# A change to a kernel

A Trainium2 kernel in raw Bass. Each change is traced through the code before it is run; then its result is given, and at the end why.

## The inputs

From the reference program:

~~~python
D_MODEL = 1024
BATCH = 1
SEQ = 256
DEPTH = 2
N_HEADS = 8
HEAD_DIM = 64
V_HEAD_DIM = 2 * HEAD_DIM
ATTN_QK_W = N_HEADS * 2 * HEAD_DIM
ATTN_V_W = N_HEADS * V_HEAD_DIM
Q_BLOCK = 128
CONV_W = 1024
CONV_K = 3
NUM_BUCKETS = 32
MAX_DISTANCE = 128
FF_DENSE = 2816
N_EXPERTS = 8
TOP_K = 2
FF_EXPERT = 3584
RMS_EPS = 1e-6
IN_W = 2 * ATTN_QK_W + ATTN_V_W + 3 * CONV_W + 2 * D_MODEL
N_DENSE_LAYERS = (DEPTH + 1) // 2
N_MOE_LAYERS = DEPTH // 2
kernel_name = "hybrid_diffattn_shortconv_moe_trunk"
_drawn_inputs = setup_inputs
def setup_inputs(seed: int = 0) -> dict:
    key = jax.random.key(seed)
    ks = jax.random.split(key, 17)
    f32 = jnp.float32
    nrm = lambda k, shape, s: (jax.random.normal(k, shape, f32) * s)
    x = jax.random.normal(ks[0], (BATCH, SEQ, D_MODEL), f32)
    rel_bias = nrm(ks[1], (NUM_BUCKETS, N_HEADS), 0.5)
    mix_norm_g = 1.0 + nrm(ks[2], (DEPTH, D_MODEL), 0.02)
    w_in = nrm(ks[3], (DEPTH, D_MODEL, IN_W), D_MODEL ** -0.5)
    lam_qk = nrm(ks[4], (DEPTH, 4, HEAD_DIM), 0.1)
    subln_g = 1.0 + nrm(ks[5], (DEPTH, V_HEAD_DIM), 0.02)
    conv_w = nrm(ks[6], (DEPTH, CONV_K, CONV_W), CONV_K ** -0.5)
    w_o_attn = nrm(ks[7], (DEPTH, ATTN_V_W, D_MODEL), ATTN_V_W ** -0.5)
    w_o_conv = nrm(ks[8], (DEPTH, CONV_W, D_MODEL), CONV_W ** -0.5)
    w_o = nrm(ks[9], (DEPTH, D_MODEL, D_MODEL), D_MODEL ** -0.5)
    ffn_norm_g = 1.0 + nrm(ks[10], (DEPTH, D_MODEL), 0.02)
    dense_w_gate_up = nrm(ks[11], (N_DENSE_LAYERS, D_MODEL, 2 * FF_DENSE), D_MODEL ** -0.5)
    dense_w_down = nrm(ks[12], (N_DENSE_LAYERS, FF_DENSE, D_MODEL), FF_DENSE ** -0.5)
    router_w = nrm(ks[13], (N_MOE_LAYERS, D_MODEL, N_EXPERTS), D_MODEL ** -0.5)
    expert_w_gate_up = nrm(ks[14], (N_MOE_LAYERS, N_EXPERTS, D_MODEL, 2 * FF_EXPERT), D_MODEL ** -0.5)
    expert_w_down = nrm(ks[15], (N_MOE_LAYERS, N_EXPERTS, FF_EXPERT, D_MODEL), FF_EXPERT ** -0.5)
    final_norm_g = 1.0 + nrm(ks[16], (D_MODEL,), 0.02)
    return {"x": x, "rel_bias": rel_bias, "mix_norm_g": mix_norm_g, "w_in": w_in,
            "lam_qk": lam_qk, "subln_g": subln_g, "conv_w": conv_w,
            "w_o_attn": w_o_attn, "w_o_conv": w_o_conv, "w_o": w_o,
            "ffn_norm_g": ffn_norm_g, "dense_w_gate_up": dense_w_gate_up,
            "dense_w_down": dense_w_down, "router_w": router_w,
            "expert_w_gate_up": expert_w_gate_up, "expert_w_down": expert_w_down,
            "final_norm_g": final_norm_g}
def setup_inputs(seed=0):
    import zlib
    import numpy as np
    out = dict(_drawn_inputs(seed))
    spreads = {}
    factors = {}
    for name, (base, spread) in spreads.items():
        noise = np.random.default_rng([zlib.crc32(name.encode()), seed]).standard_normal(out[name].shape)
        drawn = base * np.exp(spread * noise) if base else spread * noise
        out[name] = __import__('jax').numpy.asarray(drawn.astype(out[name].dtype))
    for name, factor in factors.items():
        out[name] = (out[name] * factor).astype(out[name].dtype)
    return out
~~~

## The kernel

This version passes the check below. Parts that the changes do not touch are left out, as marked.

~~~python
import math
from contextlib import ExitStack
import concourse.bass as bass
from concourse import mybir
P = 128
F32 = mybir.dt.float32
F32R = mybir.dt.float32r
I32 = mybir.dt.int32
ALU = mybir.AluOpType
ACT = mybir.ActivationFunctionType
AX = mybir.AxisListType.X
D = 1024
SEQ = 256
TT = SEQ // P
KC = D // P
# ... lines 16 to 21 left out
FE = 3584
EXPERTS = 8
CHUNK = 512
HALF = 2048
RAW = 6
# ... lines 27 to 29 left out
MSTEPS = FE // CHUNK
# ... lines 31 to 33 left out
NARROW = P // 2
LINE = 384
BIG = 1e30
MIX_HALVES = 44
DENSE_HALVES = 3 * FSTEPS
BLOCK_HALVES = 6 * MSTEPS
CYCLES = BLOCK_HALVES // RAW
MIX0 = (0, MIX_HALVES + DENSE_HALVES)
DENSE0 = MIX_HALVES
MOE0 = 2 * MIX_HALVES + DENSE_HALVES
# ... lines 44 to 73 left out
    uses, last, at, before_it = {b: 0 for b in (4, 5, 6, 7)}, {}, {}, {}
# ... lines 75 to 85 left out
NORM_AT = {0: 0, 1: MIX_HALVES, 2: MIX0[1], 3: MOE0}
# ... lines 87 to 90 left out
def build(nc, x, rel_bias, mix_norm_g, lam_qk, subln_g, conv_w, ffn_norm_g, router_w, final_norm_g,
          mix_slabs, dense_slabs, expert_slabs, bucket_of, out):
    lines = nc.dram_tensor("bias_lines", (HEADS, P, LINE), F32, kind="Internal").ap()
    with ExitStack() as ctx:
# ... lines 95 to 106 left out
        cT_lo = sb("cT_lo", [P, KC * SEQ], F32R)
# ... lines 108 to 127 left out
        before = sb("before", [P, P])
        ones = sb("ones", [P, P])
        iota_1 = sb("iota_1", [P, P])
        zero_r = sb("zero_r", [P, CHUNK], F32R)
# ... lines 132 to 151 left out
        earlier = sb("earlier", [P, EXPERTS, EXPERTS])
# ... lines 153 to 156 left out
        first = sb("first", [P, TT, EXPERTS])
# ... lines 158 to 176 left out
        bank = [ctx.enter_context(nc.psum_tensor(f"bank{b}", [P, CHUNK], F32)) for b in range(8)]
# ... lines 178 to 197 left out
        ffT_hi, ffT_lo = cT_hi[:, 0:CHUNK], cT_lo[:, 0:CHUNK]
        y_hi, y_lo = cT_hi[:, CHUNK:CHUNK + D], cT_lo[:, CHUNK:CHUNK + D]
        pick_r = cT_hi[:, 1536:1792].rearrange("p (t j) -> p t j", t=TT)
        spread_r = cT_hi[:, 1792:2048].rearrange("p (t j) -> p t j", t=TT)
# ... lines 202 to 208 stand in the diff
        silu_T, prod_T = rows[:, 0:SEQ], rows[:, SEQ:2 * SEQ]
        upper, iota_x, fold = wgt[:, 0:P], wgt[:, P:2 * P], wgt[:, 2 * P:2 * P + NARROW]
        col_no = squares[:, :, :].rearrange("p t e -> p (t e)")[:, 0:COLS * 2 * EXPERTS].rearrange(
# ... lines 212 to 218 left out
        landed = [sem(f"landed{i}") for i in range(RAW)]
        early_in = {MOE0 + i: sem(f"early_in{i}") for i in (3, 4)}
        hi_ready, lo_ready, half_used = sem("hi_ready"), sem("lo_ready"), sem("half_used")
# ... lines 222 to 249 left out
        e_silu, e_rows, e_turn, e_hi, e_lo = sem("e_silu"), sem("e_rows"), sem("e_turn"), sem("e_hi"), sem("e_lo")
# ... lines 251 to 255 left out
        col_ready, iota_ready, fold_ready = sem("col_ready"), sem("iota_ready"), sem("fold_ready")
# ... lines 257 to 271 left out
        def load_half(sp, n, src, cyc=0, slot_free=False):
            if n >= RAW and not slot_free:
                sp.wait_ge(lo_ready, n - RAW + 1 + RAW * cyc)
            sp.dma_start(w_raw[:, n % RAW, :], src).then_inc(landed[n % RAW], 16)
# ... lines 276 to 293 left out
        def split_hi(act, n, cyc=0):
# ... lines 295 to 305 left out
        def split_lo(eng, n, cyc=0):
            early = is_opening(n, cyc) and n in early_raw
            eng.wait_ge(hi_ready, n + 1 + RAW * cyc)
            if n >= MOE0 and n % RAW == 4:
                eng.tensor_tensor(in_pair(lo_slot(n)), in_pair(raw_of(n, early)), hi_slot(n),
                                  ALU.subtract).then_inc(lo_ready, 1)
            else:
                eng.tensor_tensor(lo_slot(n), raw_of(n, early), hi_slot(n), ALU.subtract).then_inc(lo_ready, 1)
        def product(pe, dst, hi, lo, whi, wlo, first, last):
            pe.matmul(dst, hi, whi, start=first, stop=False, skip_group_check=True)
            pe.matmul(dst, hi, wlo, start=False, stop=False, skip_group_check=True)
            return pe.matmul(dst, lo, whi, start=False, stop=last, skip_group_check=True)
        def half_parts(n, rows_, c):
            hi, lo = hi_slot(n), lo_slot(n)
# ... lines 320 to 366 left out
        def _(sp):
# ... lines 368 to 397 left out
            load_half(sp, n + DENSE_HALVES - 1, dense_slabs[DENSE_HALVES - 1])
            for s in range(MIX_HALVES):
                load_half(sp, MIX0[1] + s, mixer_source(1, s))
            def stream_expert(e, b, opening=False):
                def gate_up(i, m):
                    return one(expert_slabs, BLOCK_HALVES * e + 6 * m + i)
                def down_rows(i, m):
# ... lines 405 to 413 stand in the diff
                    job_in_bank(sp, 1, ("values", HEADS - 1), 7)
                    load_early(sp, MOE0 + 3, gate_up(3, 0))
                    sp.wait_ge(biased, DEPTH * HEADS)
# ... lines 417 to 438 stand in the diff
            with sp.Fori(1, last + 1) as b:
                e = sp.value_load(ctl_i[0:1, bass.ds(b + 1, 1)], min_val=0, max_val=EXPERTS - 1)
# ... lines 441 to 446 left out
        def _(pool):
# ... lines 448 to 465 left out
            def norm_split(q):
                pool.wait_ge(lo_ready, NORM_AT[q] + 1)
                split_lo(pool, NORM_AT[q] + 1)
# ... lines 469 to 474 left out
            def head_norm(head):
# ... lines 476 to 487 left out
                for t in range(TT):
                    pool.wait_ge(scaled, 2 * head + t + 1)
# ... lines 490 to 498 stand in the diff
                norm_split(2 * layer + 1)
            job_in_bank(pool, DEPTH - 1, ("turn_w", HEADS - 1), 6)
            chain(pool.memset(upper[:, 0:NARROW], 0.0))
            pool.memset(upper[:, NARROW:P], 1.0).then_inc(const_ready, 1)
            for c in range(COLS):
                chain(pool.memset(col_no[:, c, :], float(c)))
            for t in range(TT):
                pool.wait_ge(hr_hi_ready, t + 1)
                pool.tensor_tensor(hr_lo[:, t, :], hrow[:, t, :], hr_hi[:, t, :], ALU.subtract).then_inc(hr_lo_ready, 1)
# ... lines 508 to 570 left out
        def _(act):
            def bias_lines():
                for h in range(HEADS):
                    act.wait_ge(line_ps, h + 1)
                    act.activation(bias[:, h, :], bank[4 + h % 4][:, 0:LINE], ACT.Copy).then_inc(line_sb, 1)
                    if h == 0:
                        act.wait_ge(conv_ps, 1)
                        act.activation(convT[:, :, :, :].rearrange("p l w c -> p (l w c)"),
                                       bank[4][:, LINE:LINE + DEPTH * 3 * KC], ACT.Copy).then_inc(conv_sb, 1)
# ... lines 580 to 585 left out
            def norm_sums(q, t):
                if q == 0:
                    act.wait_ge(x_in[t], 16)
                elif t == 0:
                    act.wait_ge(hrow_ready, 2 * q)
                if q:
                    act.wait_ge(x_new, X_ADDS[q] - 2 * (TT - 1 - t))
                if q or t:
                    act.wait_ge(ss_ready, 2 * q + t)
                act.activation(part[:, :], X[:, t, :], ACT.Square,
                               accum_out=ssq[:, t:t + 1]).then_inc(ss_ready, 1)
            def norm_hi(q, t):
                for g in range(2):
                    act.wait_ge(norm_ps, 4 * q + 2 * t + g + 1)
# ... lines 600 to 611 stand in the diff
                    norm_sums(q, 1)
                norm_hi(q, 1)
# ... lines 614 to 617 left out
            def mixer(layer):
                n0 = MIX0[layer]
                for s in range(MIX_HALVES + 1):
                    if s < MIX_HALVES - 1:
                        split_hi(act, n0 + s + 2)
                    if s == 38 and layer == 1:
                        act.wait_ge(rtr_in, 16)
                        act.activation(rtr_parts[:, :, 0, :], rtr[:, :].rearrange("p (k e) -> p k e", e=EXPERTS),
                                       ACT.Copy).then_inc(rtr_hi_ready, 1)
# ... lines 627 to 642 left out
                    for u in range(UNITS):
# ... lines 644 to 649 left out
                        if kind != "cc":
                            act.wait_ge(half_used, n0 + s)
# ... lines 652 to 723 left out
            def dense():
                def silu(m):
                    for t in range(TT):
                        act.wait_ge(d_rows, 2 * m + 1)
                        act.activation(tok_c(part)[:, t, 0:FFW], bank[t][:, 0:FFW], ACT.Silu).then_inc(d_silu, 1)
                def turn_hi(m):
                    act.wait_ge(d_turn, m + 1)
                    act.activation(ffT_hi, bank[2][:, :], ACT.Copy).then_inc(d_hi, 1)
                n0 = DENSE0
                split_hi(act, n0 + 2)
                act.wait_ge(half_used, n0 + 2)
                silu(0)
                split_hi(act, n0 + 3)
                with act.Fori(0, (FSTEPS - 1) // 2) as it:
                    for i in range(2):
# ... lines 739 to 744 left out
                        act.wait_ge(half_used, n + 2 + RAW * it)
                        silu(m)
                turn_hi(FSTEPS - 1)
            def experts():
                act.wait_ge(hrow_ready, 8)
                for t in range(TT):
                    act.activation(hr_hi[:, t, :], hrow[:, t, :], ACT.Copy).then_inc(hr_hi_ready, 1)
# ... lines 752 to 755 left out
                act.activation(places[:, :, :].rearrange("p a e -> p (a e)"), bank[5][:, 0:3 * EXPERTS],
                               ACT.Copy).then_inc(places_out, 1)
                split_hi(act, MOE0 + 3)
                def gathered(g, i, two=False):
                    act.wait_ge(gather_ps, 4 * g + i + 1)
                    b, lo = (6, 0) if i == 0 else (3, NARROW)
                    if two:
                        act.activation(xg_two[:, 0:4, lo:lo + NARROW], bank_quads(b)[:, :, lo:lo + NARROW],
                                       ACT.Copy).then_inc(xg_act, 1)
                    else:
                        act.activation((xg_hi if i == 0 else xg_lo)[:, 0:CHUNK], bank[b][:, :],
                                       ACT.Copy).then_inc(xg_act, 1)
                def take_y(b):
                    act.wait_ge(half_used, MOE0 + BLOCK_HALVES * b)
                    act.wait_ge(spread_ready, 2 * b)
# ... lines 771 to 785 stand in the diff
                    act.activation(up_raw, bank[1][:, :], ACT.Copy).then_inc(e_rows, 1)
# ... lines 787 to 878 stand in the diff
                for i in (4, 5):
                    split_hi(act, MOE0 + i)
                wide_block(0, opening=True, next_narrow=True)
                act.wait_ge(route_ready, 1)
                last = act.value_load(ctl_i[0:1, 0:1], min_val=EXPERTS - 1, max_val=EXPERTS - 1 + SLOTS)
                with act.Fori(0, 2) as i:
# ... lines 885 to 905 left out
            act.wait_ge(e_rows, MSTEPS * EXPERTS)
# ... lines 907 to 911 left out
        def _(dve):
# ... lines 913 to 933 left out
            def add_sums(q, t):
                if t == 0:
                    dve.wait_ge(sum_ps, q)
                else:
                    dve.wait_ge(half_used, NORM_AT[q])
                for hf in range(2):
                    b = 4 + 2 * t + hf if q == 2 else 2 * hf + t
                    cols = slice(CHUNK * hf, CHUNK * (hf + 1))
                    dve.tensor_tensor(X[:, t, cols], X[:, t, cols], bank[b][:, :], ALU.add).then_inc(x_new, 1)
            def norm_lo(q, t):
                for g in range(2):
                    dve.wait_ge(hT_hi_ready, 4 * q + 2 * t + g + 1)
                    dve.tensor_tensor(k_tok(hT_lo)[:, 4 * g:4 * g + 4, P * t:P * t + P],
                                      bank_quads(NORM_BANK[q] + 2 * t + g),
# ... lines 948 to 953 stand in the diff
                if q:
                    add_sums(q, 1)
                    norm_lo(q, 0)
                norm_rows(q, 1)
                if q == 0:
                    split_lo(dve, 0)
                    norm_lo(q, 0)
                norm_lo(q, 1)
                dve.wait_ge(lo_ready, NORM_AT[q] + 2)
            def mixer(layer):
                n0 = MIX0[layer]
                for s in range(MIX_HALVES + 1):
# ... lines 966 to 983 left out
                    if s == 38 and layer == 1:
                        dve.wait_ge(rtr_hi_ready, 1)
                        dve.tensor_tensor(rtr_parts[:, :, 1, :], rtr[:, :].rearrange("p (k e) -> p k e", e=EXPERTS),
                                          rtr_parts[:, :, 0, :], ALU.subtract).then_inc(rtr_lo_ready, 1)
                    for u in range(UNITS):
# ... lines 989 to 994 left out
                        cols = slice(CHUNK * i, CHUNK * (i + 1))
# ... lines 996 to 1074 left out
                def gated(m):
                    for t in range(TT):
                        dve.wait_ge(d_silu, 2 * m + t + 1)
                        if t == 0:
                            dve.wait_ge(d_lo, m + 1)
                        dve.tensor_tensor(tok_c(rows)[:, t, 0:FFW], bank[t][:, FFW:2 * FFW], tok_c(part)[:, t, 0:FFW],
                                          ALU.mult).then_inc(d_rows, 1)
                def turn_lo(m):
                    dve.wait_ge(d_hi, m + 1)
                    dve.tensor_tensor(ffT_lo, bank[2][:, :], ffT_hi, ALU.subtract).then_inc(d_lo, 1)
# ... lines 1085 to 1098 left out
            def route():
# ... lines 1100 to 1149 left out
                dve.tensor_tensor(fold[:, :], ident[:, 0:NARROW], ident[:, NARROW:P], ALU.add).then_inc(fold_ready, 1)
            def experts():
# ... lines 1152 to 1168 left out
                def gathered(g, i, two=False):
                    dve.wait_ge(gather_ps, 4 * g + i + 1)
                    b, lo = (7, 0) if i == 1 else (6, NARROW)
                    if two:
                        dve.tensor_copy(xg_two[:, 4:KC, lo:lo + NARROW],
                                        bank_quads(b)[:, :, lo:lo + NARROW]).then_inc(xg_dve, 1)
                    else:
                        dve.tensor_copy((xg_hi if i == 1 else xg_lo)[:, CHUNK:D], bank[b][:, :]).then_inc(xg_dve, 1)
                def take_y(b):
                    for hf in range(2):
                        dve.wait_ge(y_hi_ready, 2 * b + hf + 1)
                        dve.scalar_tensor_tensor(out=y_lo[:, CHUNK * hf:CHUNK * (hf + 1)], in0=bank[4 + hf][:, :],
                                                 scalar=gate[:, 0:1], in1=y_hi[:, CHUNK * hf:CHUNK * (hf + 1)],
                                                 op0=ALU.mult, op1=ALU.subtract).then_inc(y_lo_ready, 1)
                def add_scattered(b, i):
                    t, hf = i // 2, i % 2
                    dve.wait_ge(scatter_ps, 4 * b + i + 1)
                    dve.tensor_tensor(X[:, t, CHUNK * hf:CHUNK * (hf + 1)], X[:, t, CHUNK * hf:CHUNK * (hf + 1)],
                                      bank[(6, 7, 3, 6)[i]][:, :], ALU.add).then_inc(x_add, 1)
                def gated(b, m):
# ... lines 1189 to 1206 stand in the diff
                def next_pick(b):
                    dve.wait_ge(route_ready, 1)
                    dve.wait_ge(spread_ps, b + 1)
                    make_pick(b + 1)
# ... lines 1211 to 1242 stand in the diff
                    c = CYCLES * b
                    if closing:
# ... lines 1245 to 1289 stand in the diff
                for i in (4, 5):
                    split_lo(dve, MOE0 + i)
                wide_block(0, opening=True, next_narrow=True)
                dve.wait_ge(route_ready, 1)
                last = dve.value_load(ctl_i[0:1, 0:1], min_val=EXPERTS - 1, max_val=EXPERTS - 1 + SLOTS)
                with dve.Fori(0, 2) as i:
# ... lines 1296 to 1341 left out
        def _(pe):
# ... lines 1343 to 1362 left out
            def mixer(layer):
                n0 = MIX0[layer]
                def half(s, tiles, chunks=range(4)):
                    u, hf = unit_of(s)
                    hi, lo = {"conv": (k_tok(cT_hi), k_tok(cT_lo)),
                              "attn": (k_tok(aT_hi), k_tok(aT_lo))}.get(UNIT[u][0], (k_tok(hT_hi), k_tok(hT_lo)))
                    pe.wait_ge(lo_ready, n0 + s + 1)
                    for t in tiles:
                        for c in chunks:
                            k = 4 * hf + c
                            whi, wlo = half_parts(n0 + s, 4, c)
# ... lines 1374 to 1461 left out
            def dense():
# ... lines 1463 to 1482 left out
                def gate_up(n, cyc):
                    for hf in range(2):
                        pe.wait_ge(lo_ready, n + hf + 1 + RAW * cyc)
                        for t in range(TT):
                            ins = tile_half(n, hf, t)
                        ins.then_inc(half_used, 1)
# ... lines 1489 to 1495 left out
                def down(n, cyc, m, closing=False):
                    pe.wait_ge(lo_ready, n + 1 + RAW * cyc)
                    pe.wait_ge(d_lo, m + 2)
                    for t in range(TT):
                        for j in range(2):
                            whi, wlo = half_parts(n, 2, j)
                            at = slice(SEQ * j + P * t, SEQ * j + P * t + P)
                            for hf in range(2):
                                cols = slice(CHUNK * hf, CHUNK * (hf + 1))
# ... lines 1505 to 1520 left out
            def experts():
                pe.wait_ge(rtr_lo_ready, 1)
                hi, lo = k_tok(hT_hi), k_tok(hT_lo)
                for t in range(TT):
                    norm_turn(3, t)
                    pe.wait_ge(hT_lo_ready, 12 + 2 * (t + 1))
                    for k in range(KC):
                        at = slice(P * t, P * t + P)
# ... lines 1529 to 1552 left out
                def up_half(n, cyc, b, hf, two=False):
                    pe.wait_ge(lo_ready, n + hf + 1 + RAW * cyc)
                    for c in range(4):
                        k = 4 * hf + c
                        whi, wlo = half_parts(n + hf, 4, c)
                        at = slice(P * k, P * k + P)
                        if two:
                            ins = both_parts(bank[b][:, :], xg_two[:, k, :], whi, wlo, k == 0, k == KC - 1)
                        else:
                            ins = product(pe, bank[b][:, :], xg_hi[:, at], xg_lo[:, at], whi, wlo, k == 0, k == KC - 1)
                    ins.then_inc(half_used, 1)
                def up(n, cyc, b, two=False):
                    for hf in range(2):
                        up_half(n, cyc, b, hf, two)
                def both_parts(dst, x, whi, wlo, first, last):
                    pe.matmul(dst, x, whi, start=first, stop=False, skip_group_check=True)
# ... lines 1569 to 1587 stand in the diff
                        for j in range(2):
                            whi, wlo = half_parts(n + i, 2, j)
# ... lines 1590 to 1601 stand in the diff
                    bk = (6, 7, 3, 6)[i]
                    if i == 3:
                        pe.wait_ge(x_add, 4 * b + 1)
                    cols = slice(CHUNK * hf, CHUNK * (hf + 1))
                    pe.matmul(bank[bk][:, :], spread_r[:, t, :], y_hi[:, cols], start=True, stop=False)
                    pe.matmul(bank[bk][:, :], spread_r[:, t, :], y_lo[:, cols], start=False,
# ... lines 1608 to 1620 left out
                def block(b, two=False, opening=False, closing=False):
                    c = CYCLES * b
                    turned = fold_turn if two else turn
                    pe.wait_ge(xg_act, 2 * b + 2)
                    pe.wait_ge(xg_dve, 2 * b + 2)
                    if closing:
                        pe.wait_ge(xg_both, 1)
# ... lines 1628 to 1636 stand in the diff
                        pe.wait_ge(y_lo_ready, 2 * b)
                        for i in range(3):
                            scatter(b, i)
                    up(MOE0 + 6, c, 1, two)
# ... lines 1641 to 1665 stand in the diff
                block(5, two=True)
                with pe.Fori(6, last) as b:
                    block(b)
                block(last, two=True, closing=True)
# ... lines 1670 to 1696 left out
    both = np.concatenate([w[:, c0:c0 + n], w[:, ff + c0:ff + c0 + n]], axis=1)
# ... lines 1698 to 1700 left out
def weight_slabs(w_in, w_o_attn, w_o_conv, w_o, dense_w_gate_up, dense_w_down, expert_w_gate_up, expert_w_down):
    import numpy as np
    mix = np.empty((DEPTH, MIX_HALVES, P, HALF), np.float32)
    for layer in range(DEPTH):
# ... lines 1705 to 1717 left out
    for e in range(EXPERTS):
        for m in range(MSTEPS):
            at = BLOCK_HALVES * e + 6 * m
# ... lines 1721 to 1744 left out
~~~

## The check

Each version is built for the chip and then run in the instruction-level simulator with its race detector on. The run must end, and the outputs must be finite and agree with the reference within bounds. A version can fail by a data race, a semaphore race, a deadlock, NaN or inf, wrong values, a read of memory that it has not written, or a refusal by the build. The simulator fills memory that was never written with NaN and refuses most reads of bytes that still belong to an earlier tile.

## Change 1, to the kernel above

~~~diff
--- before.py
+++ after.py
@@ -202,7 +202,8 @@
         pick = prob[:, 0, 0:256].rearrange("p (t j) -> p t j", t=TT)
         xg_hi, xg_lo = hT_hi[:, 0:D], hT_lo[:, 0:D]
         hr_hi, hr_lo = tok_d(aT_hi), tok_d(aT_lo)
-        ffT_two = ffT_hi.rearrange("p (j s) -> p j s", s=P)
+        ff_hi, ff_lo = (ffT_hi, zero_r[:, :]), (ffT_lo, cT_lo[:, CHUNK + D:2 * CHUNK + D])
+        ff_two = [hi.rearrange("p (j s) -> p j s", s=P) for hi in ff_hi]
         xg_two = xg_hi.rearrange("p (k s) -> p k s", s=P)
         xg_lo_k = xg_lo.rearrange("p (k s) -> p k s", s=P)
         gate_raw, up_raw = part[:, 0:CHUNK], part[:, CHUNK:2 * CHUNK]
@@ -405,9 +406,9 @@
                     return one(expert_slabs, BLOCK_HALVES * e + 6 * m + 4 + i)
                 def load_step(m, cyc):
                     for i in range(4):
-                        load_half(sp, MOE0 + 4 + i, gate_up(i, m), cyc)
+                        load_half(sp, MOE0 + 8 + i, gate_up(i, m), cyc)
                     for i in range(2):
-                        load_half(sp, MOE0 + 8 + i, down_rows(i, m - 1), cyc)
+                        load_half(sp, MOE0 + 12 + i, down_rows(i, m - 2), cyc)
                 for i in range(3):
                     load_half(sp, MOE0 + i, gate_up(i, 0), CYCLES * b)
                 if opening:
@@ -417,22 +418,21 @@
                     load_early(sp, MOE0 + 4, gate_up(0, 1))
                     for i in range(1, 4):
                         load_half(sp, MOE0 + 4 + i, gate_up(i, 1))
-                    load_half(sp, MOE0 + 8, down_rows(0, 0))
-                    load_half(sp, MOE0 + 9, down_rows(1, 0), slot_free=True)
-                    load_half(sp, MOE0 + 10, gate_up(0, 2), slot_free=True)
-                    load_half(sp, MOE0 + 11, gate_up(1, 2))
-                    for i in range(2, 4):
-                        load_half(sp, MOE0 + 10 + i, gate_up(i, 2))
+                    for i in range(4):
+                        load_half(sp, MOE0 + 8 + i, gate_up(i, 2), slot_free=i in (1, 2))
                     for i in range(2):
-                        load_half(sp, MOE0 + 14 + i, down_rows(i, 1))
+                        load_half(sp, MOE0 + 12 + i, down_rows(i, 0))
                     with sp.Fori(3, MSTEPS) as m:
-                        load_step(m, m - 1)
+                        load_step(m, m - 2)
                 else:
                     load_half(sp, MOE0 + 3, gate_up(3, 0), CYCLES * b)
-                    with sp.Fori(1, MSTEPS) as m:
-                        load_step(m, CYCLES * b + m - 1)
-                for i in range(2):
-                    load_half(sp, MOE0 + BLOCK_HALVES - 2 + i, down_rows(i, MSTEPS - 1), CYCLES * b)
+                    for i in range(4):
+                        load_half(sp, MOE0 + 4 + i, gate_up(i, 1), CYCLES * b)
+                    with sp.Fori(2, MSTEPS) as m:
+                        load_step(m, CYCLES * b + m - 2)
+                for k in range(2):
+                    for i in range(2):
+                        load_half(sp, MOE0 + BLOCK_HALVES - 4 + 2 * k + i, down_rows(i, MSTEPS - 2 + k), CYCLES * b)
             stream_expert(0, 0, opening=True)
             sp.wait_ge(route_ready, 1)
             last = sp.value_load(ctl_i[0:1, 0:1], min_val=EXPERTS - 1, max_val=EXPERTS - 1 + SLOTS)
@@ -490,9 +490,7 @@
                     pool.tensor_tensor(arow[:, t, :], arow[:, t, :], gsub[:, head // HEADS, :],
                                        ALU.mult).then_inc(arow_ready, 1)
             for layer in range(DEPTH):
-                if layer:
-                    norm_split(2)
-                else:
+                if layer == 0:
                     pool.wait_ge(gsub_ready, 1)
                 for h in range(HEADS):
                     head_norm(HEADS * layer + h)
@@ -600,12 +598,17 @@
                     act.activation(k_tok(hT_hi)[:, 4 * g:4 * g + 4, P * t:P * t + P],
                                    bank_quads(NORM_BANK[q] + 2 * t + g), ACT.Copy).then_inc(hT_hi_ready, 1)
             def norm(q):
+                if q == 2:
+                    split_hi(act, NORM_AT[q] + 1)
                 norm_sums(q, 0)
                 if q == 0:
                     norm_sums(q, 1)
                     split_hi(act, 0)
                     norm_hi(q, 0)
                     split_hi(act, 1)
+                elif q == 2:
+                    norm_hi(q, 0)
+                    norm_sums(q, 1)
                 else:
                     split_hi(act, NORM_AT[q] + 1)
                     norm_hi(q, 0)
@@ -771,15 +774,17 @@
                     for hf in range(2):
                         act.activation(y_hi[:, CHUNK * hf:CHUNK * (hf + 1)], bank[4 + hf][:, :], ACT.Copy,
                                        scale=gate[:, 0:1]).then_inc(y_hi_ready, 1)
-                def silu(b, m):
+                def silu(b, m, at):
+                    act.wait_ge(half_used, at)
                     act.wait_ge(e_rows, MSTEPS * b + m + 1)
                     act.activation(part[:, 0:CHUNK], bank[0][:, :], ACT.Silu).then_inc(e_silu, 1)
-                def turn_hi(b, m):
+                def turn_hi(b, m, par):
                     act.wait_ge(e_turn, MSTEPS * b + m + 1)
-                    act.activation(ffT_hi, bank[2][:, :], ACT.Copy).then_inc(e_hi, 1)
+                    act.activation(ff_hi[par], bank[2][:, :], ACT.Copy).then_inc(e_hi, 1)
                 def take_gate(b, m, at):
                     act.wait_ge(half_used, at)
                     act.wait_ge(e_rows, MSTEPS * b + m + 1)
+                    act.wait_ge(e_turn, MSTEPS * b + m)
                     act.activation(gate_raw, bank[0][:, :], ACT.Copy).then_inc(e_silu, 1)
                 def take_up(at):
                     act.wait_ge(half_used, at)
@@ -787,92 +792,98 @@
                 def fold_silu(b, m):
                     act.wait_ge(e_turn, MSTEPS * b + m + 1)
                     act.activation(silu_T, bank[2][:, 0:SEQ], ACT.Silu).then_inc(f_silu, 1)
-                def fold_hi(i2, m):
+                def fold_hi(i2, m, par):
                     act.wait_ge(f_prod, MSTEPS * i2 + m + 1)
-                    act.activation(ffT_two[:, :, 0:NARROW], prod_T.rearrange("p (j s) -> p j s", s=NARROW),
+                    act.activation(ff_two[par][:, :, 0:NARROW], prod_T.rearrange("p (j s) -> p j s", s=NARROW),
                                    ACT.Copy).then_inc(e_hi, 1)
-                def begin(b):
-                    c = CYCLES * b
-                    split_hi(act, MOE0 + 4, c)
-                    take_y(b)
-                    split_hi(act, MOE0 + 5, c)
                 def spread_out(b):
                     act.wait_ge(spread_ps, b + 1)
                     act.activation(spread_r, bank[7][:, 0:SEQ].rearrange("p (t j) -> p t j", t=TT),
                                    ACT.Copy).then_inc(spread_ready, 1)
                     act.activation(gate[:, :], bank[7][:, SEQ:SEQ + 1], ACT.Copy).then_inc(spread_ready, 1)
-                def wide_silu(b, m):
-                    act.wait_ge(half_used, MOE0 + 2 + RAW * (CYCLES * b + m))
-                    silu(b, m)
+                def begin(b, c):
+                    split_hi(act, MOE0 + 3, c)
+                    split_hi(act, MOE0 + 4, c)
+                    take_y(b)
+                    split_hi(act, MOE0 + 5, c)
                 def wide_block(b, opening=False, next_narrow=False):
                     c = CYCLES * b
                     if not opening:
-                        begin(b)
-                    for i in (6, 7, 8):
+                        begin(b, c)
+                    split_hi(act, MOE0 + 6, c)
+                    silu(b, 0, MOE0 + 2 + RAW * c)
+                    for i in range(7, 11):
                         split_hi(act, MOE0 + i, c)
-                    act.wait_ge(half_used, MOE0 + 4 + BLOCK_HALVES * b)
-                    silu(b, 0)
-                    split_hi(act, MOE0 + 9, c)
-                    turn_hi(b, 0)
-                    def step(m, m1=False):
-                        cm = c + m
-                        for i in (4, 5, 6):
-                            split_hi(act, MOE0 + i, cm)
-                        wide_silu(b, m)
-                        for i in (7, 8):
-                            split_hi(act, MOE0 + i, cm)
-                        if m1:
-                            spread_out(b)
-                        split_hi(act, MOE0 + 9, cm)
-                        turn_hi(b, m)
-                    step(1, m1=True)
-                    with act.Fori(2, MSTEPS) as m:
-                        step(m)
+                    silu(b, 1, MOE0 + 6 + RAW * c)
+                    split_hi(act, MOE0 + 11, c)
+                    turn_hi(b, 0, 0)
+                    for i in range(12, 15):
+                        split_hi(act, MOE0 + i, c)
+                    spread_out(b)
+                    with act.Fori(0, 2) as it:
+                        for j in range(2):
+                            cm = c + 2 * it + j
+                            m = 2 * it + 2 + j
+                            silu(b, m, MOE0 + 10 + RAW * cm)
+                            split_hi(act, MOE0 + 15, cm)
+                            turn_hi(b, m - 1, (j + 1) % 2)
+                            for i in range(16, 21):
+                                split_hi(act, MOE0 + i, cm)
+                    silu(b, MSTEPS - 1, MOE0 + 34 + RAW * c)
+                    split_hi(act, MOE0 + 39, c)
+                    turn_hi(b, MSTEPS - 2, 1)
+                    for i in range(40, 44):
+                        split_hi(act, MOE0 + i, c)
+                    turn_hi(b, MSTEPS - 1, 0)
+                    split_hi(act, MOE0 + 44, c)
                     for i in (0, 2):
                         gathered(b + 1, i, next_narrow)
                 def narrow_block(b, i2, closing=False):
                     c = CYCLES * b
-                    begin(b)
+                    begin(b, c)
                     split_hi(act, MOE0 + 6, c)
+                    take_gate(b, 0, MOE0 + 2 + RAW * c)
                     split_hi(act, MOE0 + 7, c)
-                    take_gate(b, 0, MOE0 + 2 + BLOCK_HALVES * b)
                     split_hi(act, MOE0 + 8, c)
-                    take_up(MOE0 + 4 + BLOCK_HALVES * b)
-                    split_hi(act, MOE0 + 9, c)
-                    def step(m, m1=False, ahead=True):
-                        cm = c + m
-                        split_hi(act, MOE0 + 4, cm)
-                        if m1:
-                            fold_silu(b, 0)
-                        else:
-                            fold_hi(i2, m - 1)
-                        split_hi(act, MOE0 + 5, cm)
-                        if m1:
-                            fold_hi(i2, 0)
-                        take_gate(b, m, MOE0 + RAW * cm)
-                        if ahead:
-                            split_hi(act, MOE0 + 6, cm)
-                        take_up(MOE0 + 2 + RAW * cm)
-                        if ahead:
-                            split_hi(act, MOE0 + 7, cm)
-                            split_hi(act, MOE0 + 8, cm)
-                        if m1:
-                            spread_out(b)
-                        if ahead:
-                            split_hi(act, MOE0 + 9, cm)
-                        fold_silu(b, m)
-                    step(1, m1=True)
-                    if closing:
-                        with act.Fori(2, MSTEPS - 1) as m:
-                            step(m)
-                        step(MSTEPS - 1, ahead=False)
-                    else:
-                        with act.Fori(2, MSTEPS) as m:
-                            step(m)
-                        gathered(b + 1, 0)
-                    fold_hi(i2, MSTEPS - 1)
+                    take_up(MOE0 + 4 + RAW * c)
+                    for i in range(9, 12):
+                        split_hi(act, MOE0 + i, c)
+                    fold_silu(b, 0)
+                    take_gate(b, 1, MOE0 + 6 + RAW * c)
+                    split_hi(act, MOE0 + 12, c)
+                    fold_hi(i2, 0, 0)
+                    take_up(MOE0 + 8 + RAW * c)
+                    split_hi(act, MOE0 + 13, c)
+                    split_hi(act, MOE0 + 14, c)
+                    spread_out(b)
+                    split_hi(act, MOE0 + 15, c)
+                    with act.Fori(0, 2) as it:
+                        for j in range(2):
+                            cm = c + 2 * it + j
+                            m = 2 * it + 2 + j
+                            fold_silu(b, m - 1)
+                            take_gate(b, m, MOE0 + 10 + RAW * cm)
+                            split_hi(act, MOE0 + 16, cm)
+                            fold_hi(i2, m - 1, (j + 1) % 2)
+                            take_up(MOE0 + 12 + RAW * cm)
+                            for i in range(17, 22):
+                                split_hi(act, MOE0 + i, cm)
+                    fold_silu(b, MSTEPS - 2)
+                    take_gate(b, MSTEPS - 1, MOE0 + 34 + RAW * c)
+                    split_hi(act, MOE0 + 40, c)
+                    fold_hi(i2, MSTEPS - 2, 1)
+                    take_up(MOE0 + 36 + RAW * c)
+                    split_hi(act, MOE0 + 41, c)
                     if not closing:
-                        gathered(b + 1, 2)
+                        split_hi(act, MOE0 + 42, c)
+                        split_hi(act, MOE0 + 43, c)
+                    fold_silu(b, MSTEPS - 1)
+                    if not closing:
+                        split_hi(act, MOE0 + 44, c)
+                    fold_hi(i2, MSTEPS - 1, 0)
+                    if not closing:
+                        for i in (0, 2):
+                            gathered(b + 1, i)
                 act.wait_ge(moe_init, 1)
                 for i in (0, 2):
                     gathered(0, i)
@@ -948,6 +959,8 @@
                                       k_tok(hT_hi)[:, 4 * g:4 * g + 4, P * t:P * t + P],
                                       ALU.subtract).then_inc(hT_lo_ready, 1)
             def norm(q):
+                if q == 2:
+                    split_lo(dve, NORM_AT[q] + 1)
                 if q:
                     add_sums(q, 0)
                 norm_rows(q, 0)
@@ -1189,18 +1202,18 @@
                     dve.wait_ge(e_silu, MSTEPS * b + m + 1)
                     dve.wait_ge(e_lo, MSTEPS * b + m + 1)
                     dve.tensor_tensor(rows[:, 0:CHUNK], bank[1][:, :], part[:, 0:CHUNK], ALU.mult).then_inc(e_rows, 1)
-                def turn_lo(b, m):
+                def turn_lo(b, m, par):
                     dve.wait_ge(e_hi, MSTEPS * b + m + 1)
-                    dve.tensor_tensor(ffT_lo, bank[2][:, :], ffT_hi, ALU.subtract).then_inc(e_lo, 1)
+                    dve.tensor_tensor(ff_lo[par], bank[2][:, :], ff_hi[par], ALU.subtract).then_inc(e_lo, 1)
                 def fold_prod(b, i2, m):
                     dve.wait_ge(f_silu, MSTEPS * i2 + m + 1)
                     dve.tensor_tensor(prod_T, bank[2][:, SEQ:2 * SEQ], silu_T, ALU.mult).then_inc(f_prod, 1)
-                def fold_lo(b, m):
+                def fold_lo(b, m, par):
                     dve.wait_ge(e_hi, MSTEPS * b + m + 1)
-                    dve.tensor_tensor(ffT_two[:, :, NARROW:P], prod_T.rearrange("p (j s) -> p j s", s=NARROW),
-                                      ffT_two[:, :, 0:NARROW], ALU.subtract).then_inc(e_lo, 1)
-                def begin(b):
-                    c = CYCLES * b
+                    dve.tensor_tensor(ff_two[par][:, :, NARROW:P], prod_T.rearrange("p (j s) -> p j s", s=NARROW),
+                                      ff_two[par][:, :, 0:NARROW], ALU.subtract).then_inc(e_lo, 1)
+                def begin(b, c):
+                    split_lo(dve, MOE0 + 3, c)
                     split_lo(dve, MOE0 + 4, c)
                     take_y(b)
                     split_lo(dve, MOE0 + 5, c)
@@ -1211,32 +1224,40 @@
                 def wide_block(b, opening=False, next_narrow=False):
                     c = CYCLES * b
                     if not opening:
-                        begin(b)
-                    for i in (6, 7, 8):
+                        begin(b, c)
+                    for i in range(6, 9):
                         split_lo(dve, MOE0 + i, c)
                     gated(b, 0)
-                    split_lo(dve, MOE0 + 9, c)
-                    turn_lo(b, 0)
-                    def step(m, m1=False):
-                        cm = c + m
-                        split_lo(dve, MOE0 + 4, cm)
-                        split_lo(dve, MOE0 + 5, cm)
-                        if m1 and not opening:
-                            for i in range(3):
-                                add_scattered(b, i)
-                        split_lo(dve, MOE0 + 6, cm)
-                        gated(b, m)
-                        split_lo(dve, MOE0 + 7, cm)
-                        if m1 and not opening:
-                            add_scattered(b, 3)
-                        split_lo(dve, MOE0 + 8, cm)
-                        if m1:
-                            next_pick(b)
-                        split_lo(dve, MOE0 + 9, cm)
-                        turn_lo(b, m)
-                    step(1, m1=True)
-                    with dve.Fori(2, MSTEPS) as m:
-                        step(m)
+                    for i in range(9, 12):
+                        split_lo(dve, MOE0 + i, c)
+                    turn_lo(b, 0, 0)
+                    if not opening:
+                        for i in range(3):
+                            add_scattered(b, i)
+                    split_lo(dve, MOE0 + 12, c)
+                    gated(b, 1)
+                    split_lo(dve, MOE0 + 13, c)
+                    if not opening:
+                        add_scattered(b, 3)
+                    split_lo(dve, MOE0 + 14, c)
+                    next_pick(b)
+                    split_lo(dve, MOE0 + 15, c)
+                    with dve.Fori(0, 2) as it:
+                        for j in range(2):
+                            cm = c + 2 * it + j
+                            m = 2 * it + 2 + j
+                            turn_lo(b, m - 1, (j + 1) % 2)
+                            split_lo(dve, MOE0 + 16, cm)
+                            gated(b, m)
+                            for i in range(17, 22):
+                                split_lo(dve, MOE0 + i, cm)
+                    turn_lo(b, MSTEPS - 2, 1)
+                    split_lo(dve, MOE0 + 40, c)
+                    gated(b, MSTEPS - 1)
+                    for i in range(41, 44):
+                        split_lo(dve, MOE0 + i, c)
+                    turn_lo(b, MSTEPS - 1, 0)
+                    split_lo(dve, MOE0 + 44, c)
                     for i in (1, 3):
                         gathered(b + 1, i, next_narrow)
                 def narrow_block(b, i2, closing=False):
@@ -1245,45 +1266,43 @@
                         dve.wait_ge(xg_act, 2 * b + 2)
                         dve.wait_ge(xg_dve, 2 * b + 2)
                         dve.tensor_copy(xg_two[:, :, NARROW:P], xg_lo_k[:, :, NARROW:P]).then_inc(xg_both, 1)
-                    begin(b)
-                    for i in (6, 7, 8, 9):
+                    begin(b, c)
+                    for i in range(6, 12):
                         split_lo(dve, MOE0 + i, c)
-                    def step(m, m1=False, ahead=True):
-                        cm = c + m
-                        split_lo(dve, MOE0 + 4, cm)
-                        if m1:
-                            fold_prod(b, i2, 0)
-                        else:
-                            fold_lo(b, m - 1)
-                        split_lo(dve, MOE0 + 5, cm)
-                        if m1:
-                            fold_lo(b, 0)
-                            for i in range(3):
-                                add_scattered(b, i)
-                        if ahead:
-                            for i in (6, 7):
+                    fold_prod(b, i2, 0)
+                    for i in range(3):
+                        add_scattered(b, i)
+                    split_lo(dve, MOE0 + 12, c)
+                    fold_lo(b, 0, 0)
+                    split_lo(dve, MOE0 + 13, c)
+                    add_scattered(b, 3)
+                    split_lo(dve, MOE0 + 14, c)
+                    if not closing:
+                        next_pick(b)
+                    split_lo(dve, MOE0 + 15, c)
+                    with dve.Fori(0, 2) as it:
+                        for j in range(2):
+                            cm = c + 2 * it + j
+                            m = 2 * it + 2 + j
+                            fold_prod(b, i2, m - 1)
+                            split_lo(dve, MOE0 + 16, cm)
+                            fold_lo(b, m - 1, (j + 1) % 2)
+                            for i in range(17, 22):
                                 split_lo(dve, MOE0 + i, cm)
-                        if m1:
-                            add_scattered(b, 3)
-                        if ahead:
-                            split_lo(dve, MOE0 + 8, cm)
-                        if m1 and not closing:
-                            next_pick(b)
-                        if ahead:
-                            split_lo(dve, MOE0 + 9, cm)
-                        fold_prod(b, i2, m)
-                    step(1, m1=True)
-                    if closing:
-                        with dve.Fori(2, MSTEPS - 1) as m:
-                            step(m)
-                        step(MSTEPS - 1, ahead=False)
-                    else:
-                        with dve.Fori(2, MSTEPS) as m:
-                            step(m)
-                        gathered(b + 1, 1)
-                    fold_lo(b, MSTEPS - 1)
+                    fold_prod(b, i2, MSTEPS - 2)
+                    split_lo(dve, MOE0 + 40, c)
+                    fold_lo(b, MSTEPS - 2, 1)
+                    split_lo(dve, MOE0 + 41, c)
                     if not closing:
-                        gathered(b + 1, 3)
+                        split_lo(dve, MOE0 + 42, c)
+                        split_lo(dve, MOE0 + 43, c)
+                    fold_prod(b, i2, MSTEPS - 1)
+                    if not closing:
+                        split_lo(dve, MOE0 + 44, c)
+                    fold_lo(b, MSTEPS - 1, 0)
+                    if not closing:
+                        for i in (1, 3):
+                            gathered(b + 1, i)
                 make_pick(0, rest_only=True)
                 for i in (1, 3):
                     gathered(0, i)
@@ -1569,19 +1588,21 @@
                     return pe.matmul(dst, x, wlo, start=False, stop=last, skip_group_check=True)
                 def turn(b, m):
                     pe.wait_ge(e_rows, MSTEPS * b + m + 2)
+                    pe.wait_ge(e_lo, MSTEPS * b + m + 1)
                     for j in range(4):
                         ins = pe.transpose(bank[2][:, P * j:P * j + P], rows[:, P * j:P * j + P], ident[:, :])
                     ins.then_inc(e_turn, 1)
                 def fold_turn(b, m):
                     pe.wait_ge(e_silu, MSTEPS * b + m + 1)
                     pe.wait_ge(e_rows, MSTEPS * b + m + 2)
+                    pe.wait_ge(e_lo, MSTEPS * b + m + 1)
                     for i, raw in enumerate((gate_raw, up_raw)):
                         for j in range(4):
                             at = SEQ * i + NARROW * j
                             ins = pe.matmul(bank[2][:, at:at + NARROW], raw[:, P * j:P * j + P], fold[:, :],
                                             start=True, stop=True, skip_group_check=True)
                     ins.then_inc(e_turn, 1)
-                def down(n, cyc, b, m, two=False, first=False):
+                def down(n, cyc, b, m, par, two=False, first=False):
                     pe.wait_ge(e_lo, MSTEPS * b + m + 2)
                     for i in range(2):
                         pe.wait_ge(lo_ready, n + i + 1 + RAW * cyc)
@@ -1590,12 +1611,13 @@
                             at = slice(P * (2 * i + j), P * (2 * i + j) + P)
                             for hf in range(2):
                                 cols = slice(CHUNK * hf, CHUNK * (hf + 1))
+                                start = first and i + j == 0
                                 if two:
-                                    ins = both_parts(bank[4 + hf][:, :], ffT_hi[:, at], whi[:, cols], wlo[:, cols],
-                                                     first and i + j == 0, False)
+                                    ins = both_parts(bank[4 + hf][:, :], ff_hi[par][:, at], whi[:, cols], wlo[:, cols],
+                                                     start, False)
                                 else:
-                                    ins = product(pe, bank[4 + hf][:, :], ffT_hi[:, at], ffT_lo[:, at],
-                                                  whi[:, cols], wlo[:, cols], first and i + j == 0, False)
+                                    ins = product(pe, bank[4 + hf][:, :], ff_hi[par][:, at], ff_lo[par][:, at],
+                                                  whi[:, cols], wlo[:, cols], start, False)
                         ins.then_inc(half_used, 1)
                 def scatter(b, i):
                     t, hf = i // 2, i % 2
@@ -1628,9 +1650,8 @@
                     up(MOE0, c, 0, two)
                     up(MOE0 + 2, c, 1, two)
                     pe.wait_ge(e_silu, MSTEPS * b + 1)
-                    up_half(MOE0 + 4, c, 0, 0, two)
+                    up(MOE0 + 4, c, 0, two)
                     turned(b, 0)
-                    up_half(MOE0 + 4, c, 0, 1, two)
                     if opening:
                         pe.wait_ge(places_out, 1)
                     else:
@@ -1641,25 +1662,29 @@
                     if not opening:
                         scatter(b, 3)
                     spread(b, opening)
-                    down(MOE0 + 8, c, b, 0, two, first=True)
-                    turned(b, 1)
-                    with pe.Fori(2, MSTEPS) as m:
-                        cm = c + m - 1
-                        up(MOE0 + 4, cm, 0, two)
-                        up(MOE0 + 6, cm, 1, two)
-                        down(MOE0 + 8, cm, b, m - 1, two)
-                        turned(b, m)
+                    def step(n, m, cyc, par, first=False):
+                        pe.wait_ge(e_silu, MSTEPS * b + m)
+                        up(n, cyc, 0, two)
+                        turned(b, m - 1)
+                        up(n + 2, cyc, 1, two)
+                        down(n + 4, cyc, b, m - 2, par, two, first)
+                    step(MOE0 + 8, 2, c, 0, first=True)
+                    with pe.Fori(0, 2) as it:
+                        for j in range(2):
+                            step(MOE0 + 14 + 6 * j, 2 * it + 3 + j, c + 2 * it, (j + 1) % 2)
+                    turned(b, MSTEPS - 1)
                     if not closing:
                         pe.wait_ge(spread_ready, 2 * b + 2)
                         if not opening:
                             pe.wait_ge(x_add, 4 * b + 4)
                         gather(b + 1)
-                    down(MOE0 + BLOCK_HALVES - 2, c, b, MSTEPS - 1, two)
-                pe.wait_ge(fold_ready, 1)
+                    down(MOE0 + BLOCK_HALVES - 4, c, b, MSTEPS - 2, 1, two)
+                    down(MOE0 + BLOCK_HALVES - 2, c, b, MSTEPS - 1, 0, two)
                 gather(0)
                 block(0, opening=True)
                 pe.wait_ge(route_ready, 1)
                 last = pe.value_load(ctl_i[0:1, 0:1], min_val=EXPERTS - 1, max_val=EXPERTS - 1 + SLOTS)
+                pe.wait_ge(fold_ready, 1)
                 with pe.Fori(0, 2) as i:
                     block(2 * i + 1, two=True)
                     block(2 * i + 2)
~~~

### Trace

1. Hunks in diff order.
 - Views: `ff_hi` and `ff_lo` become two-deep; parity 1 lives in `zero_r` and `cT_lo[:, 1536:2048]`.
 - SP: expert halves are reordered so that down rows trail gate/up by two steps.
 - Pool: `norm_split(2)` goes. ACT `norm(2)` issues `split_hi` of half `NORM_AT[2]+1` first, and DVE `norm(2)` now does its `split_lo`.
 - ACT experts: `silu`, `turn_hi`, `take_gate`, `fold_hi` and both block bodies are rewritten (semaphores `half_used`, `e_rows`, `e_turn`, `e_hi`).
 - DVE experts: the mirror of that (`e_lo`, `f_prod`, `x_add`).
 - PE: `turn` and `fold_turn` wait on `e_lo`; `down` takes a parity; a new `step`; `gather` now stands before two downs; the `fold_ready` wait moves.

2. Load numbering. MSTEPS is 3584/512 = 7, BLOCK_HALVES 42, CYCLES 7. `load_step(m, m-2)` puts gate/up m at 8+6(m-2): m=2 gives 8..11 with down 0 at 12,13; m=3 gives 14..17 with down 1 at 18,19; m=6 gives 32..35 with down 4 at 36,37. The tail gives 38..41 for downs 5 and 6. PE `step(MOE0 + 14 + 6 * j, 2 * it + 3 + j, c + 2 * it, ...)` gives starts 14, 20, 26, 32 for m=3..6, with downs at 18, 24, 30, 36. They agree. In the opening, `slot_free=i in (1, 2)` marks 9 and 10, the same two halves as before.

3. norm(2). NORM_AT[2] is 77. ACT issues `split_hi` 78 before `norm_sums(2, 0)`. DVE issues `split_lo` 78 before `add_sums(2, 0)`; its wait on `hi_ready` does not depend on anything DVE does later in norm. All `lo_ready` increments around 78 now come from DVE, in order, and `dve.wait_ge(lo_ready, NORM_AT[q] + 2)` still holds. Half 77's `split_lo` is in lines left out.

4. Two-deep ff. Could `turn_hi(m)` overwrite the parity that `down(m-2)` still reads? `turn_hi` waits `e_turn` for `turned(m)`, which PE issues in step m+1, after `down(m-2)` in step m. The Trainium skill's TensorE page states that matmuls complete in program order, so this closes. Parities match: ACT/DVE use `(j + 1) % 2` for m-1 = 1,2,3,4; PE uses 1,0,1,0 for downs 1..4, then 1 and 0 for 5 and 6. Other uses of `zero_r` are in lines left out.

5. Banks 0, 1, 2. `up(n, 0)` of step m waits `e_silu` 7b+m, so the bank 0 reader of m-1 is done. `turned(m-1)` waits `e_rows` 7b+m+1, so bank 1's reader is done before `up(n + 2, 1)`. Bank 2 is guarded by the added `e_lo` wait (turn_lo of the previous step). In narrow blocks `take_gate` waits `e_turn` 7b+m, so `fold_turn(m-1)` has finished with `gate_raw` and `up_raw`. All ordered.

6. How many hi/lo slots exist? `hi_slot(n)` and `lo_slot(n)` take no cycle, and the previous loops (`Fori(2, MSTEPS)` around `step(m)`) advance six halves per trip on the same n. So the slot count divides 6. The previous DVE split half 45 (MOE0+9 at cm=6) before `turn_lo(b, 6)`, and PE used halves 40 and 41 only after that. A count of 1, 2 or 3 would then have 45 replacing a half not yet used (44, 43 or 42). The count is therefore 6: half 45 replaces 39, which was used by then. The same reasoning says that half 44 occupies the slot of half 38. The body of `split_hi` is left out, but it has to wait until half 38 is used, `half_used >= MOE0 + 39`, or it would race with PE.

7. Start of a wide block under six slots. ACT: 7..10 need `half_used` up to 5; `silu(1)` waits 6, and PE reaches 8 (halves 0..7) once `turned(0)` has `gated(0)`. Hi 12 needs 7. Middle trip, it=0 j=1: hi 21 needs 16, and PE reaches 20 before it needs more. No stall.

8. End of block 0 (c=0), first trip through the tail. PE: `step(MOE0 + 32, 6, ...)` uses 32..35, then `down(36)` uses 36 and 37, leaving `half_used` at MOE0+38. Then `turned(b, MSTEPS - 1)`, then `gather(b + 1)`, and only afterwards `down(MOE0 + BLOCK_HALVES - 4, ...)`, which uses half 38.
 ACT: `silu(b, 6)`, hi 39, `turn_hi(5)`, hi 40..43 (43 needs 38, met), `turn_hi(6)`, then `split_hi(act, MOE0 + 44, c)`, which needs 39. That is not met until PE passes the gather. After it come `gathered(b + 1, 0)` and `(b + 1, 2)`.

9. Can PE pass the gather without ACT? `gathered` shows the banks. ACT reads `(6, 0) if i == 0` at `gather_ps` 4g+1; DVE reads `(6, NARROW)` for i=3 at 4g+4. Both are whole-bank copies in a wide gather (`bank[b][:, :]`). So piece 3 overwrites bank 6 after piece 0, and PE must not write it until ACT has copied piece 0 (`xg_act`). The body of `gather` is left out, yet without such a wait the passing version would lose piece 0 or collide on the bank.
 So PE waits in piece 3 for ACT's `gathered(1, 0)`; ACT stands in front of it at hi 44; hi 44 waits for half 38; half 38 is used by PE after the gather. DVE stands at `split_lo(dve, MOE0 + 44, c)`, waiting on `hi_ready`. SP stalls behind `lo_ready`. This is a closed cycle.

10. Did the old order have it? Before, the gather came with `half_used` at 40, and hi 45 needed exactly 40, so ACT got through. Moving two more halves (38, 39) behind the gather lowered the count by two, while the splits ahead of `gathered` fell by only one (45 to 44). The narrow block has the same shape: hi 44 stands before `fold_hi(6)` and `gathered(b + 1, 0)`.

11. The rest, briefly. `fold_ready` is still waited on before the first narrow block. `begin` now splits 3, 4 and 5, following 44, which is the next block's half 2: continuous. The closing block stops at 41 and gathers nothing, so it has no such cycle.

12. Weighing. Loads, parities and bank guards hold. The cycle in steps 8 and 9 is met on every schedule at the end of block 0, before any output is written. It rests on the six slots deduced in step 6 and on bank 6's reuse. Were `split_hi` not to wait, the result would be a race on the slot of half 38 instead, which is less likely. The forecast is a deadlock among ACT, PE and DVE.

Verdict before the run: it deadlocks (chance of passing: 7 in 100).

### Result

The version failed with a data race.

~~~text
PsumBankConflict: PSUM bank conflict (core 0): DVE READ(bank1) and the earlier PE WRITE(bank1) both use PSUM bank 1, partitions 0-31, and nothing orders them: the earlier instruction is PE instruction #3494 and engine DVE is only synchronized with PE instructions through #3482.
Prior Instruction I-9844 :  PE Matmult out=[dt.float32@bank1_set:[[512, 128], [1, 512]]] in=[dt.float32r@hT_set+3584:[[4096, 128], [1, 512]], dt.float32r@hT_set+2944:[[4096, 128], [1, 128]]] start_tensor_calc=False stop_tensor_calc=True tile_size=(128, 128) tile_position=(0, 0)  update:S[half_used]++1
Current Instruction I-5191 : DVE TensorTensor wait:S[e_lo]>=1 out=[dt.float32@rows_set:[[1024, 128], [1, 512]]] in=[dt.float32@bank1_set:[[512, 128], [1, 512]], dt.float32@part_set:[[1024, 128], [1, 512]]] op=AluOpType.mult  update:S[e_rows]++1
~~~

## Trying a fix

The DVE instruction is `gated(0, 0)`, reading `bank[1]`; PE #3494 is the stopping matmul of half `MOE0 + 3`. `gated` waits only for `e_silu` and `e_lo`. Change 1 lowered ACT's first `silu` threshold to `MOE0 + 2`, covering bank 0 only. #3482 is 12 matmuls, one half, earlier: likely half 2, known through hi 8 and six slots. `gated(1)`, the loop's and the last lack halves 7, 11 to 29, and 35 alike. A repair must make `gated` await bank 1's last half: 4, 8, `12 + RAW * cm`, 36; waiting in DVE keeps `silu` early. With six slots, steps 8 to 10 also predict a deadlock: half 44 needs half 38, used after the gather. Gathered copies must precede split 44 in all four block bodies.

~~~diff
--- before.py
+++ after.py
@@ -836,7 +836,7 @@
                         split_hi(act, MOE0 + i, c)
                     turn_hi(b, MSTEPS - 1, 0)
-                    split_hi(act, MOE0 + 44, c)
                     for i in (0, 2):
                         gathered(b + 1, i, next_narrow)
+                    split_hi(act, MOE0 + 44, c)
                 def narrow_block(b, i2, closing=False):
                     c = CYCLES * b
@@ -879,10 +879,9 @@
                         split_hi(act, MOE0 + 43, c)
                     fold_silu(b, MSTEPS - 1)
-                    if not closing:
-                        split_hi(act, MOE0 + 44, c)
                     fold_hi(i2, MSTEPS - 1, 0)
                     if not closing:
                         for i in (0, 2):
                             gathered(b + 1, i)
+                        split_hi(act, MOE0 + 44, c)
                 act.wait_ge(moe_init, 1)
                 for i in (0, 2):
@@ -1199,5 +1198,6 @@
                     dve.tensor_tensor(X[:, t, CHUNK * hf:CHUNK * (hf + 1)], X[:, t, CHUNK * hf:CHUNK * (hf + 1)],
                                       bank[(6, 7, 3, 6)[i]][:, :], ALU.add).then_inc(x_add, 1)
-                def gated(b, m):
+                def gated(b, m, at):
+                    dve.wait_ge(half_used, at)
                     dve.wait_ge(e_silu, MSTEPS * b + m + 1)
                     dve.wait_ge(e_lo, MSTEPS * b + m + 1)
@@ -1228,5 +1228,5 @@
                     for i in range(6, 9):
                         split_lo(dve, MOE0 + i, c)
-                    gated(b, 0)
+                    gated(b, 0, MOE0 + 4 + RAW * c)
                     for i in range(9, 12):
                         split_lo(dve, MOE0 + i, c)
@@ -1236,5 +1236,5 @@
                             add_scattered(b, i)
                     split_lo(dve, MOE0 + 12, c)
-                    gated(b, 1)
+                    gated(b, 1, MOE0 + 8 + RAW * c)
                     split_lo(dve, MOE0 + 13, c)
                     if not opening:
@@ -1249,16 +1249,16 @@
                             turn_lo(b, m - 1, (j + 1) % 2)
                             split_lo(dve, MOE0 + 16, cm)
-                            gated(b, m)
+                            gated(b, m, MOE0 + 12 + RAW * cm)
                             for i in range(17, 22):
                                 split_lo(dve, MOE0 + i, cm)
                     turn_lo(b, MSTEPS - 2, 1)
                     split_lo(dve, MOE0 + 40, c)
-                    gated(b, MSTEPS - 1)
+                    gated(b, MSTEPS - 1, MOE0 + 36 + RAW * c)
                     for i in range(41, 44):
                         split_lo(dve, MOE0 + i, c)
                     turn_lo(b, MSTEPS - 1, 0)
-                    split_lo(dve, MOE0 + 44, c)
                     for i in (1, 3):
                         gathered(b + 1, i, next_narrow)
+                    split_lo(dve, MOE0 + 44, c)
                 def narrow_block(b, i2, closing=False):
                     c = CYCLES * b
@@ -1298,10 +1298,9 @@
                         split_lo(dve, MOE0 + 43, c)
                     fold_prod(b, i2, MSTEPS - 1)
-                    if not closing:
-                        split_lo(dve, MOE0 + 44, c)
                     fold_lo(b, MSTEPS - 1, 0)
                     if not closing:
                         for i in (1, 3):
                             gathered(b + 1, i)
+                        split_lo(dve, MOE0 + 44, c)
                 make_pick(0, rest_only=True)
                 for i in (1, 3):
~~~

Each `gated` now waits for the last matmul into bank 1, which PE can issue without that `gated`. The gathered copies no longer stand behind half 44, so PE can finish the gather and use half 38; the split order is unchanged. The remaining risks are other uses of `zero_r`, the left-out body of `gather`, and a later bank or slot fault hidden by the first stop. Passing is more likely than not. Chance of passing: 70 in 100.

The patched version passed the check.

The run confirms that the patched version has neither the reported race nor a deadlock; it was not run on a chip. The `half_used` waits cure the race and keep the early `silu`. The reordering was not tested alone: it guesses at the left-out `split_hi` and `gather`, and gives up splitting half 44 before the copies. "must precede split 44 in all four block bodies" is too strong: the printed banks show only ACT's copy of bank 6 in piece 3's way, so DVE's two moves may be surplus order.

## Why change 1 failed

The rule is that accesses of two engines to one PSUM bank on the same partitions need an order between them, and that a read which wants the finished sum must come after the sum's last matmul, here in the second half of each step's `up` into `bank[1]`. The second part comes from the accumulation: only the matmul at `k == KC - 1` completes the sum.

Before the change, `act.wait_ge(half_used, MOE0 + 4 + BLOCK_HALVES * b)` stood before `silu(b, 0)`, and `wide_silu` waited for MOE0+8 at m=1, so `e_silu` carried bank 1's completion to DVE.

A chip would be harmed. VectorE could multiply an unfinished sum, and the Trainium skill's PSUM page says a TensorE write meeting a VectorE read in one bank and quadrant raises `PSUM_COLLISION` and spoils the read.

The trace in hindsight. Step 5 went wrong in its close, "All ordered". Its sentence "`turned(m-1)` waits `e_rows` 7b+m+1, so bank 1's reader is done before `up(n + 2, 1)`" holds, but it orders only the next write after the read. The read after the write was not checked, and step 12 repeated the false claim that bank guards hold. Step 7 even wrote "`silu(1)` waits 6", which is right for bank 0, but bank 1 needs 8. The removed waits in `wide_block` showed the loss, while `take_up(MOE0 + 4 + RAW * c)` kept such a wait in narrow blocks.

The deadlock of steps 8 and 9 was not reached: the race comes at the first `gated`, before it. The patched version moved half 44 behind the gathered copies and cured the race in one run, so its pass does not tell whether the old order would have hung. The deadlock stays plausible but unproved, since the body of `gather` is left out.

To carry over. When a wait on a producer's count is lowered so that one reader starts sooner, list every other engine that got its order through that reader's semaphore, and check for each bank or tile it reads or writes that the new count still covers the accesses it must follow.
